# A change to a kernel

A Trainium2 kernel in raw Bass for eight cores. Each change is traced through the code before it is run; then its result is given, and at the end why.

## The inputs

From the reference program:

~~~python
D_MODEL = 1024
BATCH = 16
SEQ = 2048
DEPTH = 2
DEC_BATCH = 128
DEC_SEQ = 8
HEAD_DIM = 64
N_HEADS = D_MODEL // 128
KV_HEADS = N_HEADS // 4
Q_W = N_HEADS * HEAD_DIM
KV_W = KV_HEADS * HEAD_DIM
WINDOW = 128
CHUNK = 128
GM_GROUPS = 4
GM_W = D_MODEL // 2
GM_GW = GM_W // GM_GROUPS
SC_W = D_MODEL // 2
CONV_W = 3
D_FF = 2816
N_BRANCH = 3
IN_COLS = Q_W + 2 * KV_W + 2 * GM_W + 3 * SC_W
ALPHA = (2.0 * DEPTH) ** 0.25
BETA = (8.0 * DEPTH) ** -0.25
LN_EPS = 1e-5
def setup_inputs(seed: int = 0) -> dict:
    key = jax.random.key(seed)
    ks = iter(jax.random.split(key, 32))
    def nrm(shape, scale):
        return jax.random.normal(next(ks), shape, jnp.float32) * scale
    L, D = DEPTH, D_MODEL
    return {
        "x_prompt": nrm((BATCH, SEQ, D), 1.0),
        "x_sample": nrm((DEC_BATCH, DEC_SEQ, D), 1.0),
        "cache_k_win": nrm((L, DEC_BATCH, WINDOW, KV_HEADS, HEAD_DIM), 1.0),
        "cache_v_win": nrm((L, DEC_BATCH, WINDOW, KV_HEADS, HEAD_DIM), 1.0),
        "state_mixconv": nrm((L, DEC_BATCH, CONV_W - 1, SC_W), 1.0),
        "state_ffnconv": nrm((L, DEC_BATCH, CONV_W - 1, 2 * D_FF), 1.0),
        "w_in": nrm((L, D, IN_COLS), D ** -0.5),
        "w_gate": nrm((L, D, N_BRANCH * D), D ** -0.5),
        "b_gate": nrm((L, N_BRANCH * D), 0.1),
        "gmlp_ln_g": 1.0 + nrm((L, GM_W), 0.1),
        "gmlp_ln_b": nrm((L, GM_W), 0.1),
        "gmlp_ws": nrm((L, GM_GROUPS, CHUNK, CHUNK), CHUNK ** -0.5),
        "gmlp_bs": 1.0 + nrm((L, GM_GROUPS, CHUNK), 0.1),
        "mixconv_w": nrm((L, CONV_W, SC_W), CONV_W ** -0.5),
        "attn_sinks": nrm((L, N_HEADS), 0.5),
        "p_attn": nrm((L, Q_W, D), BETA * Q_W ** -0.5),
        "p_gmlp": nrm((L, GM_W, D), BETA * GM_W ** -0.5),
        "p_conv": nrm((L, SC_W, D), BETA * SC_W ** -0.5),
        "w_o": nrm((L, D, D), BETA * D ** -0.5),
        "ln1_g": 1.0 + nrm((L, D), 0.1),
        "ln1_b": nrm((L, D), 0.1),
        "w_up": nrm((L, D, 2 * D_FF), D ** -0.5),
        "ffn_conv_w": nrm((L, CONV_W, 2 * D_FF), CONV_W ** -0.5),
        "ffn_conv_b": nrm((L, 2 * D_FF), 0.02),
        "w_down": nrm((L, D_FF, D), BETA * D_FF ** -0.5),
        "ln2_g": 1.0 + nrm((L, D), 0.1),
        "ln2_b": nrm((L, D), 0.1),
    }
~~~

## The kernel

This version passes the check below. Parts that the changes do not touch are left out, as marked.

~~~python
import numpy as np
from contextlib import ExitStack
import concourse.bass as bass
import concourse.mybir as mybir
from concourse.bass_utils import run_bass_kernel_spmd
F32 = mybir.dt.float32
BF16 = mybir.dt.bfloat16
AF = mybir.ActivationFunctionType
ALU = mybir.AluOpType
D = 1024
DFF = 2816
NUP = 44
L = 2
# ... lines 14 to 28 left out
    def inc(self, *event):
        self.n += self.step
        assert not self.final or self.table[event] == self.n, event
        self.table[event] = self.n
        return self.sem, self.step
    def after(self, *event):
        if self.final:
            return self.sem, self.table[event]
        return self.sem, self.step
# ... lines 38 to 45 left out
    def wait_ge(self, sem, value):
        if self.seen.get(sem.name, 0) < value:
            self.e.wait_ge(sem, value)
            self.seen[sem.name] = value
class Group:
    def __init__(self, gi, kind, b, g, ngrp):
        self.gi, self.kind, self.b, self.g = gi, kind, b, g
        self.prompt = kind == 'p'
        self.nt = 8 if self.prompt else 1
        self.halves = [(0, 512), (512, 512)] if self.prompt else [(0, 128)]
        self.nh = len(self.halves)
# ... lines 57 to 59 left out
def mixer_steps(nt, prompt):
# ... lines 61 to 63 left out
    proj.append(('mc', 0))
    att = []
    if prompt:
        for t in range(nt + 2):
            if t < nt:
                att.append(('score', t))
            if 0 <= t - 1 < nt:
                att.append(('pv', t - 1))
            if 0 <= t - 2 < nt:
                att.append(('tr', t - 2))
    else:
        att.append(('sample', 0))
    out = []
    while proj or att:
        if proj:
            out.append(proj.pop(0))
# ... lines 80 to 92 stand in the diff
    if nt == 1:
        return [(j, which, 0) for j in range(hf * 11, hf * 11 + 11) for which in 'ag']
    late = [(j, which, 1) for j in range(4) for which in 'ag'] if hf == 0 else []
    out = late + [(j, which, h) for j in range(11 if hf else 4, hf * 11 + 10) for which in 'ag' for h in range(2)]
    return out + [(hf * 11 + 10, which, h) for h in range(2) for which in 'ag']
def early(i):
    return i // 2, 'ag'[i % 2], 0
# ... lines 100 to 114 stand in the diff
        self.ngrp = seqlen // 1024
        self.table, self.final = table, final
        self.bank_of = table.setdefault('bank_of', {})
        self.nc = bass.Bass("TRN2", target_bir_lowering=False, dynamic_dma_scratch_size=4096)
        self.groups = []
        for b in range(nseq):
            for g in range(self.ngrp):
                self.groups.append(Group(len(self.groups), 'p', b, g, self.ngrp))
        self.groups.append(Group(len(self.groups), 's', 0, 0, 1))
# ... lines 124 to 170 left out
    def alloc(self, es):
# ... lines 172 to 174 left out
        self.x_tok = sb("x_tok", [128, 8, D], F32)
# ... lines 176 to 184 left out
        self.lnbc = sb("lnbc", [128, 2, 1024], F32)
# ... lines 186 to 215 left out
        self.dve_done = count("dve_done")
        self.pool_done = count("pool_done")
# ... lines 218 to 225 left out
        self.xT_in = [count("xT_in%d" % t, 16) for t in range(8)]
# ... lines 227 to 239 left out
    def make_pieces(self):
        self.pieces = []
        for grp in self.groups:
            for l in range(L):
                first = len(self.pieces)
                def add(parts, pe_event):
                    nel = max(off + k * n for (off, (k, n), _) in parts)
                    self.pieces.append(dict(parts=parts, l=l, pidx=len(self.pieces) - first, nel=nel,
                                            fresh=grp.gi == 0, pe_event=pe_event))
                def win(c0, n):
                    return [(0, (8, n), self.w_in[l, :, c0:c0 + n].rearrange("(k p) c -> p k c", p=128))]
                gi = grp.gi
                add(win(C_Q, 512), ('q', gi, l, 3, grp.nh - 1))
                add(win(C_K, 256), ('v', gi, l, grp.nt - 1))
                add(win(C_GU, 512), ('gu', gi, l, 3))
                add(win(C_GV, 512), ('gv', gi, l, grp.nt - 1))
                add(win(C_SB, 512), ('sb', gi, l, 3))
                end = ('mc', gi, l) if grp.state_out else ('sh', gi, l, 3)
                add(win(C_SC, 512), end)
                add(win(C_SH, 512), end)
                for dp in range(4):
                    for i in range(3):
                        c0 = i * 1024 + dp * 256
                        add([(0, (8, 256), self.w_gate[l, :, c0:c0 + 256].rearrange("(k p) c -> p k c", p=128)),
                             (2048, (4, 256), self.p_br[i][l, :, dp * 256:(dp + 1) * 256].rearrange("(k p) c -> p k c", p=128))],
                            ('br', gi, l, dp, i, 1))
                for ch in range(2):
                    add([(0, (8, 512), self.w_o[l, :, ch * 512:(ch + 1) * 512].rearrange("(k p) c -> p k c", p=128))],
                        ('wo', gi, l, grp.nt - 1))
                for hf in range(2):
                    for (j0, nj) in UP_PIECES[hf]:
                        n = nj * 128
                        end = ('us', gi, l, j0, 'g') if grp.state_out else ('up', gi, l, j0 + nj - 1, 'g', grp.nh - 1)
                        add([(0, (8, n), self.w_up[l, :, j0 * 128:j0 * 128 + n].rearrange("(k p) c -> p k c", p=128)),
# ... lines 274 to 284 left out
    def p_fcb(self, l, col):
        return self.prm[:, l, 36 + col:36 + col + 1]
    def p_fcw(self, l, k, col):
        return self.prm[:, l, 80 + k * 44 + col:80 + k * 44 + col + 1]
# ... lines 289 to 294 stand in the diff
        i = (j % 3) * 4 + (2 if which == 'g' else 0) + h
        return self.tf[:, i, :] if i < 8 else self.macc[:, i - 8, :]
    def tensor(self, e):
        w = Waits(e)
# ... lines 299 to 302 left out
        def take(reader, *tile, banks=1):
            used[0] += used[0] % banks
            b = used[0] % 8
            used[0] += banks
            for i in range(b, b + banks):
                if freed[i] is not None:
                    w.wait_ge(*freed[i])
                freed[i] = reader
            self.bank_of[tile] = b
            return pb[:, b, :] if banks == 1 else pb[:, b:b + 2, :].rearrange("p a b -> p (a b)")
        w.wait_ge(*pool.after('identf'))
        for l in range(L):
            w.wait_ge(*self.prm_in.after(l, 4))
            st = self.tf[:, l, :]
            p = take(dve.after('prm', l), 'prm', l)
            e.transpose(p[:, 0:80], st[0:80, 0:128], self.identf[0:80, 0:80])
            e.transpose(p[:, 80:208], st[0:128, 128:256], self.identf[:])
            e.transpose(p[:, 208:212], st[0:4, 256:384], self.identf[0:4, 0:4]).then_inc(*pe.inc('prm', l))
        def gmlp_prep(grp, l):
# ... lines 322 to 326 left out
            p = take(dve.after('wst', gi, l), 'wst', gi, l)
# ... lines 328 to 331 left out
        def build_xT(grp, n, t):
            w.wait_ge(*self.xT_in[t].after(grp.gi, n))
        def half_major(grp, h, wv, c0, *ev):
            h0, cols = grp.halves[h]
            p = take(self.end_of_use(*ev, h), *ev, h)
            for kc in range(8):
                r = e.matmul(p[:, 0:cols], lhsT=wv[:, kc, c0:c0 + 128], rhs=xT[:, kc, h0:h0 + cols],
                             start=(kc == 0), stop=(kc == 7))
            r.then_inc(*pe.inc(*ev, h))
        def feature_major(grp, n, wv, c0, nk, src, event, readers):
            ps = []
            for h in range(grp.nh):
                ps.append(take(readers[h], *event, h))
            for kc in range(nk):
                for h, (h0, cols) in enumerate(grp.halves):
                    r = e.matmul(ps[h][:, 0:cols], lhsT=wv[:, kc, c0:c0 + 128], rhs=src(kc, h0, cols),
# ... lines 348 to 356 left out
        def gmlp_block(grp, l, t):
# ... lines 358 to 363 left out
            u, c0 = 12 + t // 2, (t % 2) * 512
            p = take(dve.after('sv', gi, l, t), 'gm', gi, l, t)
            for g in range(4):
                r = e.matmul(p[:, g * 128:(g + 1) * 128], lhsT=ar[:, u, c0 + g * 128:c0 + (g + 1) * 128],
                             rhs=self.wst[:, g, :], start=True, stop=True)
            r.then_inc(*pe.inc('gm', gi, l, t))
        def cache_prep(grp, l):
            gi = grp.gi
            w.wait_ge(*self.k_cache_in.after(gi, l, 3))
            for q4 in range(4):
                p = take(act.after('kcT', gi, l, q4), 'kcT', gi, l, q4)
                for j in range(4):
                    r = e.transpose(p[:, j * 128:(j + 1) * 128], self.ckst[:, q4 * 4 + j, :], self.identf[:])
                r.then_inc(*pe.inc('kcT', gi, l, q4))
        def mixer(grp, l):
            gi, nt, nh = grp.gi, grp.nt, grp.nh
# ... lines 380 to 387 stand in the diff
                if what == 'q':
                    w.wait_ge(*self.w_in_slot[n % NSLOT].after(n))
                    half_major(grp, half, wq, (i % 4) * 128, 'q', gi, l, i % 4)
                elif what == 'k':
                    w.wait_ge(*self.w_in_slot[(n + 1) % NSLOT].after(n + 1))
                    half_major(grp, half, wkv, 0, 'k', gi, l)
                else:
# ... lines 395 to 398 left out
                    p = take(end_of_use, 'v', gi, l, i)
# ... lines 400 to 402 left out
            for what, i in mixer_steps(nt, grp.prompt):
                if what == 'gu':
                    w.wait_ge(*self.w_in_slot[n_gu % NSLOT].after(n_gu))
                    feature_major(grp, n_gu, self.wview(n_gu, 0, 8, 512), i * 128, 8, from_x, ('gu', gi, l, i),
                                  [act.after('gu', gi, l, i, h) for h in range(nh)])
                elif what == 'gv':
                    w.wait_ge(*self.w_in_slot[n_gv % NSLOT].after(n_gv))
                    p = take(dve.after('gv_g', gi, l, i), 'gv', gi, l, i)
# ... lines 411 to 413 left out
                elif what == 'sb':
                    w.wait_ge(*self.w_in_slot[n_sb % NSLOT].after(n_sb))
                    feature_major(grp, n_sb, self.wview(n_sb, 0, 8, 512), i * 128, 8, from_x, ('sb', gi, l, i),
                                  [act.after('sb', gi, l, i, h) for h in range(nh)])
# ... lines 418 to 421 left out
                elif what == 'sc':
                    if i == 0 and not grp.prompt:
                        w.wait_ge(*self.smix_in.after(gi, l))
                        p = take(dve.after('u_past', gi, l), 'smix', gi, l)
# ... lines 426 to 429 left out
                    feature_major(grp, n_sc, self.wview(n_sc, 0, 8, 512), i * 128, 8, from_x, ('sc', gi, l, i),
                                  [act.after('sc', gi, l, i, h) for h in range(nh)])
                elif what == 'sh':
                    w.wait_ge(*self.w_in_slot[n_sh % NSLOT].after(n_sh))
                    feature_major(grp, n_sh, self.wview(n_sh, 0, 8, 512), i * 128, 8, from_x, ('sh', gi, l, i),
                                  [dve.after('u', gi, l, i, h) for h in range(nh)])
                elif what == 'mc' and grp.state_out:
                    pc = take(act.after('mc_c', gi, l), 'mc_c', gi, l)
                    ph = take(dve.after('mc', gi, l), 'mc_h', gi, l)
                    token_major(pc, 512, nt - 1, self.wview(n_sc, 0, 8, 512))
                    token_major(ph, 512, nt - 1, self.wview(n_sh, 0, 8, 512)).then_inc(*pe.inc('mc', gi, l))
                elif what == 'score':
                    w.wait_ge(*act.after('k', gi, l, nh - 1))
                    if not grp.first:
                        w.wait_ge(*dve.after('v_carry_in', gi, l))
                    for gI in range(2):
                        for c in ([1] if grp.first and i == 0 else [0, 1]):
                            p = take(act.after('exp', gi, l, i, gI, c), 'score', gi, l, i, gI, c)
# ... lines 448 to 451 left out
                elif what == 'pv':
                    w.wait_ge(*dve.after('v', gi, l, i))
                    w.wait_ge(*dve.after('prob', gi, l, i, 1, 1))
                    ps = [take(dve.after('attn', gi, l, i, gI), 'pv', gi, l, i, gI) for gI in range(2)]
# ... lines 456 to 463 left out
                elif what == 'tr':
                    attn_tr(grp, l, i)
                elif what == 'sample':
                    attention_sample(grp, l)
        def attn_tr(grp, l, t):
            gi = grp.gi
            w.wait_ge(*dve.after('attn', gi, l, t, 1))
            p = take(act.after('attnT', gi, l, t), 'attnT', gi, l, t)[:].bitcast(BF16)
# ... lines 472 to 474 left out
        def attention_sample(grp, l):
# ... lines 476 to 478 left out
            for gI in range(2):
                lo, hi = gI * 64, (gI + 1) * 64
                p = take(act.after('exp0', gi, l, gI), 'score0', gi, l, gI)
# ... lines 482 to 487 left out
            ps = [take(act.after('o0', gi, l, hq, 1), 'pv0', gi, l, hq) for hq in range(2)]
# ... lines 489 to 495 left out
            for gI in range(2):
                lo, hi = gI * 64, (gI + 1) * 64
                p = take(act.after('exp', gi, l, 0, gI, 1), 'score', gi, l, 0, gI, 1)
# ... lines 499 to 503 left out
            ps = [take(dve.after('attn', gi, l, 0, gI), 'pv', gi, l, 0, gI) for gI in range(2)]
# ... lines 505 to 512 left out
        def sample_ffn_prep(grp, l):
            gi = grp.gi
            for q in range(11):
                w.wait_ge(*self.sffn_in[q % 2].after(gi, l, q))
                p = take(dve.after('stT', gi, l, q), 'stT', gi, l, q)
# ... lines 518 to 520 left out
        def merge(grp, l):
            gi, nt, nh = grp.gi, grp.nt, grp.nh
            n = self.piece(gi, l, 7)
            for dp in range(4):
                for i in range(3):
# ... lines 526 to 528 left out
                    for d2 in range(2):
                        ev = (gi, l, dp, i, d2)
                        feature_major(grp, n, wg, d2 * 128, 8, from_x, ('gate',) + ev, [act.after('gate', *ev, h) for h in range(nh)])
                        if i == 0:
                            w.wait_ge(*act.after('attnT', gi, l, nt - 1))
                        elif i == 1:
                            w.wait_ge(*dve.after('gm', gi, l, nt - 1))
                        else:
                            w.wait_ge(*dve.after('conv', gi, l, 3, nh - 1))
                        feature_major(grp, n, wp, d2 * 128, 4, lambda kc, h0, cols: ar[:, i * 4 + kc, h0:h0 + cols],
                                      ('br',) + ev, [dve.after('gated', *ev, h) for h in range(nh)])
                    n += 1
        def wo(grp, l):
            gi, nt = grp.gi, grp.nt
            n = self.piece(gi, l, 19)
            w.wait_ge(*dve.after('merged', gi, l, 6, grp.nh - 1))
# ... lines 545 to 547 left out
            for t in range(nt):
                p = take(dve.after('x1', gi, l, t), 'wo', gi, l, t, banks=2)
# ... lines 550 to 552 left out
                for ch, kc in order:
                    if kc == 7:
                        w.wait_ge(*dve.after('merged', gi, l, 7, grp.nh - 1))
# ... lines 556 to 558 left out
        def ffn(grp, l):
            gi, nt, nh = grp.gi, grp.nt, grp.nh
            n = self.piece(gi, l, 21)
            def up(j, which, h):
                k, (j0, nj) = next((k, pc) for k, pc in enumerate(UP_PIECES[0] + UP_PIECES[1]) if pc[0] <= j < pc[0] + pc[1])
                w.wait_ge(*self.w_in_slot[(n + k) % NSLOT].after(n + k))
                for t in range(4 * h, min(4 * h + 4, nt)):
                    build_xT(grp, 2 * l + 1, t)
                wv = self.wview(n + k, 0 if which == 'a' else 8 * nj * 128, 8, nj * 128)
                half_major(grp, h, wv, (j - j0) * 128, 'up', gi, l, j, which)
                if grp.state_out and (j, which, h) == (j0 + nj - 1, 'g', nh - 1):
                    for part in 'ag':
                        p = take(act.after('us', gi, l, j0, part), 'us', gi, l, j0, part)
                        wv = self.wview(n + k, 0 if part == 'a' else 8 * nj * 128, 8, nj * 128)
                        token_major(p, nj * 128, nt - 1, wv).then_inc(*pe.inc('us', gi, l, j0, part))
            def down(p, hf, t, js):
                for ch in range(2):
                    for jl in js:
                        r = e.matmul(p[:, ch * 512:(ch + 1) * 512], lhsT=ar[:, 11 + jl, t * 128:(t + 1) * 128],
                                     rhs=ar[:, jl, ch * 512:(ch + 1) * 512], start=(jl == 0), stop=(jl == 10))
# ... lines 579 to 601 stand in the diff
                gmlp_prep(grp, 0)
            for l in range(L):
                if not grp.prompt:
                    cache_prep(grp, l)
                mixer(grp, l)
# ... lines 607 to 620 left out
    def scalar(self, e):
# ... lines 622 to 628 left out
            return self.pb[:, b:b + 2, :].rearrange("p a b -> p (a b)")
        for i in range(4):
            w.wait_ge(*self.const_in.after('sinks'))
            e.activation(self.E[:, i, :], tf[:, 2 * i:2 * i + 2, :].rearrange("p a b -> p (a b)"), AF.Exp).then_inc(*act.inc('E', i))
        e.activation(self.esink[:], self.esink[:], AF.Exp).then_inc(*act.inc('esink'))
# ... lines 634 to 639 stand in the diff
            gi = grp.gi
            w.wait_ge(*pool.after('ln', gi, n, t, 'out'))
            if t >= 4:
# ... lines 643 to 650 stand in the diff
                scale_x(grp, n, t)
            elif what == 'c':
                cast_x(grp, n, t)
        def evict(grp, unit, *ev):
# ... lines 655 to 657 left out
        def root(*ev):
            w.wait_ge(*dve.after(*ev, 'var'))
            st = self.lnst[:, ev[-1] % 4, :]
            e.activation(st[:, 14:15], st[:, 13:14], AF.Sqrt, bias=EPS, scale=1.0).then_inc(*act.inc(*ev, 'std'))
        def mixer(grp, l):
# ... lines 663 to 671 left out
            for what, i in qkv_order(nt, True, l == 0):
# ... lines 673 to 677 left out
                elif what == 'k':
# ... lines 679 to 685 left out
                elif what != 'v':
# ... lines 687 to 693 left out
            for what, i in mixer_steps(nt, grp.prompt):
                if what == 'gu':
                    evict(grp, 4 + i, 'gu', gi, l, i)
                elif what == 'gv':
# ... lines 698 to 701 left out
                elif what == 'sb':
                    evict(grp, 8 + i, 'sb', gi, l, i)
                elif what == 'sc':
# ... lines 705 to 709 left out
                elif what == 'mc' and grp.state_out:
# ... lines 711 to 713 left out
                elif what == 'score':
# ... lines 715 to 721 left out
                elif what == 'tr':
                    attn_tr(grp, l, i)
                elif what == 'sample':
# ... lines 725 to 744 left out
        def merge(grp, l):
# ... lines 746 to 748 left out
            for dp in range(4):
                for i in range(3):
                    for d2 in range(2):
                        ev = (gi, l, dp, i, d2)
                        w.wait_ge(*pe.after('gate', *ev))
                        for h, (h0, cols) in enumerate(grp.halves):
# ... lines 755 to 757 left out
                                         bias=self.p_bg(l, i * 8 + dp * 2 + d2), scale=1.0).then_inc(*act.inc('gate', *ev, h))
                            order.append((*ev, h))
                            k += 1
        def ffn(grp, l):
# ... lines 762 to 768 stand in the diff
                    w.wait_ge(*pool.after('edge1', gi, l, j, 'g', h))
                else:
                    w.wait_ge(*dve.after('tap0', gi, l, j, 'g', h))
                if not grp.prompt:
# ... lines 773 to 779 stand in the diff
                w.wait_ge(*pe.after('up', gi, l, j, which, h))
                p = ps('up', gi, l, j, which, h)
                if j >= 3:
                    w.wait_ge(*pool.after('h', gi, l, j - 3, h))
                elif j == 2 and nxt:
                    w.wait_ge(*pe.after('wst', nxt[0].gi, nxt[1]))
                    if not nxt[0].prompt:
                        w.wait_ge(*dve.after('gbias', nxt[0].gi, nxt[1]))
                e.activation(self.ff_slot(j, which, h)[:, 0:cols], p[:, 0:cols], AF.Identity,
                             bias=self.p_fcb(l, col), scale=w2).then_inc(*act.inc('tap2', gi, l, j, which, h))
                if grp.prompt and not (grp.last and h == 1):
                    if h == 1 and not grp.first:
                        w.wait_ge(*pool.after('edge1', gi, l, j, which, 0))
                    elif h == 0 and not grp.first:
                        w.wait_ge(*pool.after('edge1', gi - 1, l, j, which, 1))
                    edge = self.upc[:, l, col, (grp.g * 2 + h) % 2, :]
                    e.activation(edge[:, 0:2], p[:, cols - 2:cols], AF.Identity, bias=0.0, scale=w0)
# ... lines 797 to 805 stand in the diff
                        stg = self.stg0 if part == 'a' else self.stg1
                        w.wait_ge(*pe.after('us', gi, l, j0, part))
                        w.wait_ge(*self.stage_before['us' + part, gi, l, j0])
                        e.copy(stg[:, 0:nj * 128], ps('us', gi, l, j0, part)[:, 0:nj * 128]).then_inc(
                            *act.inc('us', gi, l, j0, part))
            for hf in range(2):
                if hf == 0 and nt > 1:
                    for what, i in steps(UP_ACT):
                        if what == 'i':
                            up(*early(i))
                        else:
                            norm_step(grp, 2 * l + 1, what, i)
                for item in up_rest(nt, hf):
                    up(*item)
# ... lines 820 to 835 stand in the diff
        w = Waits(e)
        pe, act, dve, pool = self.pe_done, self.act_done, self.dve_done, self.pool_done
        ar, tb, tf, macc, uT = self.ar, self.tb, self.tf, self.macc, self.uT
        def ps(*tile):
# ... lines 840 to 862 left out
        def gmlp_prep(grp, l):
# ... lines 864 to 867 left out
            e.tensor_tensor(self.wst[:], ps('wst', gi, l)[:].rearrange("p (g t) -> p g t", g=4),
                            self.maskt[:, mi, :].unsqueeze(1).to_broadcast([128, 4, 128]), ALU.mult).then_inc(*dve.inc('wst', gi, l))
        def row_stats(src, nchunk, *ev):
            st = self.lnst[:, ev[-1] % 4, :]
            for c in range(nchunk):
                r = e.bn_stats(st[:, c * 6:(c + 1) * 6], src[:, c * 512:(c + 1) * 512])
            r.then_inc(*dve.inc(*ev, 'bn'))
            w.wait_ge(*dve.after(*ev, 'bn'))
            e.bn_aggr(st[:, 12:14], st[:, 0:6 * nchunk]).then_inc(*dve.inc(*ev, 'var'))
            return st
        def inverse(*ev):
            st = self.lnst[:, ev[-1] % 4, :]
            w.wait_ge(*act.after(*ev, 'std'))
            e.reciprocal(st[:, 15:16], st[:, 14:15]).then_inc(*dve.inc(*ev, 'rstd'))
        def ln_rows(grp, n, t):
            gi = grp.gi
            x = self.x_tok[:, t, :]
            if t >= 4:
                w.wait_ge(*act.after('ln', gi, n, t - 4, 'scaled'))
            st = row_stats(x, 2, 'ln', gi, n, t)
            w.wait_ge(*self.ln_in.after(gi, n, 1))
# ... lines 889 to 894 stand in the diff
            w.wait_ge(*self.gbs_in.after(gi, l))
            sv = tf[:, 6 + t % 2, :] if grp.prompt else tf[:, 3, :]
            e.tensor_tensor(sv, ps('gm', gi, l, t)[:, 0:512], self.gbias[:].rearrange("p g t -> p (g t)"), ALU.add).then_inc(
                *dve.inc('sv', gi, l, t))
            w.wait_ge(*dve.after('sv', gi, l, t))
            w.wait_ge(*act.after('gu', gi, l, 3, min(t // 4, grp.nh - 1)))
            gu = ar[:, 4:8, t * 128:(t + 1) * 128]
            e.tensor_tensor(gu, gu, sv.rearrange("p (g t) -> p g t", g=4), ALU.mult).then_inc(*dve.inc('gm', gi, l, t))
        def conv_chunk(grp, l, c):
            gi = grp.gi
            for h, (h0, cols) in enumerate(grp.halves):
# ... lines 906 to 917 left out
                e.tensor_scalar(tmp, u2, self.p_mixw(l, 2, c), None, ALU.mult).then_inc(*dve.inc('cv2', gi, l, c, h))
                w.wait_ge(*dve.after('cv2', gi, l, c, h))
                e.scalar_tensor_tensor(tmp, u1, self.p_mixw(l, 1, c), tmp, ALU.mult, ALU.add).then_inc(*dve.inc('cv1', gi, l, c, h))
                w.wait_ge(*dve.after('cv1', gi, l, c, h))
                e.scalar_tensor_tensor(tmp, u0, self.p_mixw(l, 0, c), tmp, ALU.mult, ALU.add).then_inc(*dve.inc('cv0', gi, l, c, h))
                w.wait_ge(*dve.after('cv0', gi, l, c, h))
                w.wait_ge(*act.after('sb', gi, l, c, h))
                e.tensor_tensor(sbv, sbv, tmp, ALU.mult).then_inc(*dve.inc('conv', gi, l, c, h))
        def mixer(grp, l):
            gi, nt, nh = grp.gi, grp.nt, grp.nh
# ... lines 928 to 938 left out
            for what, i in mixer_steps(nt, grp.prompt):
                if what == 'gv':
                    w.wait_ge(*pe.after('gv', gi, l, i))
                    p = ps('gv', gi, l, i)[:, 0:512]
                    st = row_stats(p, 1, 'gv', gi, l, i)
                    inverse('gv', gi, l, i)
                    w.wait_ge(*dve.after('gv', gi, l, i, 'rstd'))
# ... lines 946 to 949 left out
                    e.scalar_tensor_tensor(tmp, p, st[:, 12:13], self.glnbc[:, 0, :], ALU.subtract, ALU.mult).then_inc(
# ... lines 951 to 953 left out
                    e.scalar_tensor_tensor(out, tmp, st[:, 15:16], self.glnbc[:, 1, :], ALU.mult, ALU.add).then_inc(
# ... lines 955 to 957 left out
                elif what == 'sb':
# ... lines 959 to 962 left out
                elif what == 'sc' and i == 0:
# ... lines 964 to 968 left out
                    elif grp.first:
# ... lines 970 to 973 left out
                elif what == 'sh':
                    w.wait_ge(*pe.after('sh', gi, l, i))
                    for h, (h0, cols) in enumerate(grp.halves):
# ... lines 977 to 984 left out
                        e.tensor_tensor(dst, src, scv, ALU.mult).then_inc(*dve.inc('u', gi, l, i, h))
                    conv_chunk(grp, l, i)
                elif what == 'mc':
# ... lines 988 to 990 left out
                    if grp.state_out:
# ... lines 992 to 995 left out
                        e.tensor_tensor(self.stg1[:, :], ps('mc_h', gi, l)[:, 0:512], tf[:, 2, :], ALU.mult).then_inc(*dve.inc('mc', gi, l))
                elif what == 'score':
# ... lines 998 to 1000 left out
                elif what == 'pv':
                    attn_norm(grp, l, i)
                elif what == 'sample':
# ... lines 1004 to 1012 left out
        def prob(t, table, gI, exp_event, event):
            w.wait_ge(*act.after(*exp_event))
            e.tensor_tensor(t, t, self.E[:, table, gI * 512:(gI + 1) * 512], ALU.mult).then_inc(*dve.inc(*event))
        def attn_norm(grp, l, t):
# ... lines 1017 to 1021 left out
            for gI in range(2):
                e.tensor_tensor(sc[:, gI * 4:(gI + 1) * 4].unsqueeze(2), pv[gI][:, :, 64:65],
                                self.esink[:, l, gI * 4:(gI + 1) * 4].unsqueeze(2), ALU.add).then_inc(*dve.inc('den', gi, l, t, gI))
# ... lines 1025 to 1027 left out
            for gI in range(2):
                e.tensor_tensor(tb[:, 8 + t % 2, gI * 256:(gI + 1) * 256].rearrange("p (h d) -> p h d", h=4), pv[gI][:, :, 0:64],
                                sc[:, 8 + gI * 4:8 + (gI + 1) * 4].unsqueeze(2).to_broadcast([128, 4, 64]), ALU.mult
                                ).then_inc(*dve.inc('attn', gi, l, t, gI))
        def merge(grp, l):
# ... lines 1033 to 1035 left out
            for dp in range(4):
                for i in range(3):
                    for d2 in range(2):
# ... lines 1039 to 1041 left out
                        for h, (h0, cols) in enumerate(grp.halves):
# ... lines 1043 to 1049 left out
                            if i == 0:
                                e.tensor_tensor(mac, p, gate, ALU.mult).then_inc(*dve.inc('gated', *ev, h))
                                continue
# ... lines 1053 to 1055 left out
                            e.tensor_tensor(tmp, p, gate, ALU.mult).then_inc(*dve.inc('gated', *ev, h))
# ... lines 1057 to 1059 left out
                            e.tensor_tensor(out, mac, tmp, ALU.add).then_inc(*dve.inc(*done))
        def wo(grp, l):
            gi, nt = grp.gi, grp.nt
            w.wait_ge(*dve.so_far())
            for t in range(nt):
                w.wait_ge(*pe.after('wo', gi, l, t))
                if l == 0:
                    w.wait_ge(*self.x_in[t].after('x', gi))
                x = self.x_tok[:, t, :]
                e.scalar_tensor_tensor(x, x, ALPHA, ps2('wo', gi, l, t), ALU.mult, ALU.add).then_inc(*dve.inc('x1', gi, l, t))
                w.wait_ge(*dve.after('x1', gi, l, t))
                ln_rows(grp, 2 * l + 1, t)
        def taps(grp, l, j, which, h):
            gi = grp.gi
            cols = grp.halves[h][1]
            col = j if which == 'a' else 22 + j
            w0, w1 = self.p_fcw(l, 0, col), self.p_fcw(l, 1, col)
            w.wait_ge(*pe.after('up', gi, l, j, which, h))
            ev = (gi, l, j, which, h)
            p = ps('up', *ev)[:, 0:cols]
            c0 = self.ff_slot(j, which, h)[:, 0:cols]
            w.wait_ge(*act.after('tap2', *ev))
            if grp.prompt:
                if not (grp.last and h == 1):
                    w.wait_ge(*act.after('edge', *ev))
                e.scalar_tensor_tensor(c0[:, 1:cols], p[:, 0:cols - 1], w1, c0[:, 1:cols], ALU.mult, ALU.add).then_inc(*dve.inc('tap1', *ev))
                w.wait_ge(*dve.after('tap1', *ev))
                e.scalar_tensor_tensor(c0[:, 2:cols], p[:, 0:cols - 2], w0, c0[:, 2:cols], ALU.mult, ALU.add).then_inc(*dve.inc('tap0', *ev))
            else:
                c0 = c0.rearrange("p (s j) -> p s j", j=8)
                p = p.rearrange("p (s j) -> p s j", j=8)
                cy = self.stT[:, col, :, :]
                e.scalar_tensor_tensor(c0[:, :, 1:8], p[:, :, 0:7], w1, c0[:, :, 1:8], ALU.mult, ALU.add).then_inc(*dve.inc('tap1', *ev))
                w.wait_ge(*dve.after('tap1', *ev))
                e.scalar_tensor_tensor(c0[:, :, 2:8], p[:, :, 0:6], w0, c0[:, :, 2:8], ALU.mult, ALU.add).then_inc(*dve.inc('tap0', *ev))
                w.wait_ge(*dve.after('tap0', *ev))
                e.scalar_tensor_tensor(c0[:, :, 0:1], cy[:, :, 1:2], w1, c0[:, :, 0:1], ALU.mult, ALU.add).then_inc(*dve.inc('past1', *ev))
                w.wait_ge(*dve.after('past1', *ev))
                e.scalar_tensor_tensor(c0[:, :, 0:2], cy[:, :, 0:2], w0, c0[:, :, 0:2], ALU.mult, ALU.add).then_inc(*dve.inc('past0', *ev))
        def ffn(grp, l):
            gi, nt = grp.gi, grp.nt
            for hf in range(2):
# ... lines 1102 to 1104 left out
                for t in range(nt):
                    w.wait_ge(*pe.after('dn', gi, l, hf, t))
                    x = self.x_tok[:, t, :]
                    p = ps2('dn', gi, l, hf, t)
                    if hf == 0:
                        w.wait_ge(*pool.after('ln', gi, 2 * l + 1, t, 'out'))
                        e.scalar_tensor_tensor(x, x, ALPHA, p, ALU.mult, ALU.add).then_inc(*dve.inc('x2', gi, l, hf, t))
                    else:
                        e.tensor_tensor(x, x, p, ALU.add).then_inc(*dve.inc('x2', gi, l, hf, t))
                        w.wait_ge(*dve.after('x2', gi, l, hf, t))
# ... lines 1115 to 1123 left out
        for grp in self.groups:
# ... lines 1125 to 1136 left out
    def pool(self, e):
# ... lines 1138 to 1144 left out
        def load(n):
# ... lines 1146 to 1149 left out
            if n >= NSLOT:
                w.wait_ge(*pe.after(*self.pieces[n - NSLOT]['pe_event']))
                if self.pieces[n - NSLOT]['fresh']:
                    w.wait_ge(*self.w_saved[s].after(self.pieces[n - NSLOT]['l'], self.pieces[n - NSLOT]['pidx']))
            if pc['fresh']:
# ... lines 1155 to 1163 left out
        def load_wd(grp, l, hf):
# ... lines 1165 to 1167 left out
            else:
                w.wait_ge(*pe.after('dn', gi, l, 0, grp.nt - 1))
# ... lines 1170 to 1181 left out
        def load_xb(gi, t):
# ... lines 1183 to 1185 left out
            if t >= 5:
                w.wait_ge(*self.xT_in[t - 5].after(gi, 0))
            elif gi > 0:
                for t2 in range(self.groups[gi - 1].nt):
                    w.wait_ge(*self.xT_in[t2].after(gi - 1, 2 * L - 1))
            r0 = grp.g * 1024 + t * 128
            src = self.xp[grp.b, r0:r0 + 128, :] if grp.prompt else self.xs
            e.dma_start(out=self.x_bf16(0, t), in_=src).then_inc(*self.xb_in[t % 5].inc(gi, t))
        def ln_out(grp, n, t):
# ... lines 1195 to 1201 stand in the diff
                *pool.inc('ln', gi, n, t, 'out'))
        load(0)
        for t in range(5):
            load_xb(0, t)
# ... lines 1206 to 1209 left out
        for grp in self.groups:
            gi, nh = grp.gi, grp.nh
            for l in range(L):
# ... lines 1213 to 1215 left out
                load_wd(grp, l, 0)
                for t in range(grp.nt):
                    ln_out(grp, 2 * l + 1, t)
                for i in range(19, 21):
# ... lines 1220 to 1227 stand in the diff
                        w.wait_ge(*pool.after('edge1', gi, l, j, 'g', h))
                    if not grp.prompt:
                        w.wait_ge(*dve.after('past0', gi, l, j, 'a', h))
# ... lines 1231 to 1236 stand in the diff
                        c0 = self.ff_slot(j, which, h)
                        edge = self.upc[:, l, col, 1 - (grp.g * 2 + h) % 2, :]
                        w.wait_ge(*dve.after('tap0', *ev))
                        e.tensor_tensor(c0[:, 0:2], c0[:, 0:2], edge[:, 0:2], ALU.add).then_inc(*pool.inc('edge0', *ev))
# ... lines 1241 to 1249 stand in the diff
                        product(*item)
                        if item[0] in ends and item[1:] == ('g', nh - 1):
                            load(n + NSLOT)
                            n += 1
                    while pend:
                        finish()
# ... lines 1256 to 1264 left out
    def sync(self, e):
# ... lines 1266 to 1273 left out
        for l in range(L):
            st = tf[:, l, :]
            w.wait_ge(*act.after('E', 0))
            e.dma_start(out=st[0:24, 0:128], in_=self.b_gate[l]).then_inc(*self.prm_in.inc(l, 0))
            e.dma_start(out=st[24:36, 0:128], in_=self.mixw[l]).then_inc(*self.prm_in.inc(l, 1))
            e.dma_start(out=st[36:80, 0:128], in_=self.fcb[l]).then_inc(*self.prm_in.inc(l, 2))
            e.dma_start(out=st[0:128, 128:256], in_=self.fcw[l, 0:128, :]).then_inc(*self.prm_in.inc(l, 3))
            e.dma_start(out=st[0:4, 256:384], in_=self.fcw[l, 128:132, :]).then_inc(*self.prm_in.inc(l, 4))
            w.wait_ge(*self.prm_in.after(l, 4))
        def save(n):
            if n >= len(self.pieces) or not self.pieces[n]['fresh']:
# ... lines 1285 to 1289 left out
        def save_wd(grp, l, hf):
            if grp.gi:
                return
            w.wait_ge(*self.wd_in.after(0, l, hf))
            for i, (u0, u1) in enumerate(((0, 6), (6, 11))):
                e.dma_start(out=self.scr_wd[l, hf, :, u0 * 1024:u1 * 1024],
# ... lines 1296 to 1302 stand in the diff
            e.dma_start_transpose(out=self.xT[:, :, t * 128:(t + 1) * 128], in_=self.x_bf16(n, t)).then_inc(
                *self.xT_in[t].inc(gi, n))
        def gmlp_prep(grp, l):
            gi = grp.gi
            if gi or l:
                pg, pl = (gi, l - 1) if l else (gi - 1, L - 1)
                w.wait_ge(*dve.after('merged', pg, pl, 7, self.groups[pg].nh - 1))
# ... lines 1310 to 1321 left out
        def ln_load(gi, n, g_ap, b_ap):
            if n > 1 or gi:
                pg, pn = (gi, n - 1) if n > 1 else (gi - 1, 4)
                w.wait_ge(*pool.after('ln', pg, pn, self.groups[pg].nt - 1, 'out'))
            e.dma_start(out=self.lnbc[:, 0, :], in_=g_ap.partition_broadcast(128)).then_inc(*self.ln_in.inc(gi, n, 0))
            e.dma_start(out=self.lnbc[:, 1, :], in_=b_ap.partition_broadcast(128)).then_inc(*self.ln_in.inc(gi, n, 1))
# ... lines 1328 to 1372 left out
        def ffn(grp, l):
            gi, nt = grp.gi, grp.nt
            n = self.piece(gi, l, 21)
            for hf in range(2):
# ... lines 1377 to 1395 left out
                if hf == 1 and l == L - 1:
                    nxt = self.groups[gi + 1] if gi + 1 < len(self.groups) else None
                    if nxt:
                        w.wait_ge(*pe.after('up', gi, l, 21, 'g', grp.nh - 1))
                        for t in range(min(nxt.nt, 5)):
                            transpose_x(nxt, 0, t)
                    for t in range(nt):
                        w.wait_ge(*pool.after('ln', gi, 4, t, 'out'))
                        if grp.prompt:
                            r0 = grp.g * 1024 + t * 128
                            e.dma_start(out=self.y_p[grp.b, r0:r0 + 128, :], in_=self.x_tok[:, t, :]).then_inc(*self.y_out[t].inc(gi))
                        else:
                            e.dma_start(out=self.y_s, in_=self.x_tok[:, 0, :]).then_inc(*self.y_out[0].inc(gi))
                        if nxt and (nxt.prompt or t == 0):
                            w.wait_ge(*self.y_out[t].after(gi))
                            src = self.xs
                            if nxt.prompt:
                                r0 = nxt.g * 1024 + t * 128
                                src = self.xp[nxt.b, r0:r0 + 128, :]
# ... lines 1415 to 1426 left out
        for grp in self.groups:
# ... lines 1428 to 1452 left out
    def stage_order(self):
        self.stage_before = {}
        last0 = last1 = None
        for grp in self.groups:
            if not grp.state_out:
                continue
# ... lines 1459 to 1537 left out
def run_cores(inp, ncores, nseq, seqlen):
# ... lines 1539 to 1544 left out
    for i in range(ncores):
# ... lines 1546 to 1552 left out
        in_maps.append(m)
# ... lines 1554 to 1575 left out
~~~

## The check

Each version is built for the chip and then run in the instruction-level simulator with its race detector on. The run must end, and the outputs must be finite and agree with the reference within bounds. A version can fail by a data race, a semaphore race, a deadlock, NaN or inf, wrong values, a read of memory that it has not written, or a refusal by the build. The simulator fills memory that was never written with NaN and refuses most reads of bytes that still belong to an earlier tile.

## Change 1, to the kernel above

~~~diff
--- before.py
+++ after.py
@@ -80,13 +80,12 @@
         if att:
             out.append(att.pop(0))
     return out
-WO_ACT = 'r0 s0 r1 s1 c0 r2 s2 c1 e0 r3 s3 c2 e1 r4 c3 s4 e2 r5 e3 s5'
-UP_PE = 'i0 i1 T4 i2 T5 i3 i4 T6 i5 T7 i6 i7'
-UP_ACT = 'i0 c4 r6 e4 s6 r7 c5 s7 i1 e5 i2 c6 e6 c7 i3 e7 i4 i5 i6 i7'
-DN_ACT = 'r0 s0 r1 s1 r2 s2 c0 r3 s3 e0 c1 r4 s4 e1 c2 r5 s5 e2 c3 r6 s6 e3 c4'
-QKV_PE = 'q0 q1 T5 q2 q3 T6 k0 T7 v0 v1 v2 v3'
-QKV_ACT = 'e4 q0 c5 r7 q1 s7 e5 q2 c6 q3 e6 c7 k0 e7'
-END_ACT = 'r0 s0 e0 r1 s1 e1 r2 s2 e2 r3 s3 e3 r4 s4 e4 r5 s5 e5 r6 s6 e6 e7 r7 s7'
+WO_ACT = 'r0 s0 r1 s1 c0 r2 s2 c1 r3 s3 c2 r4 c3 s4 r5 s5 c4 r6 s6'
+UP_ACT = 'i0 r7 c5 i1 c6 i2 s7 i3 i4 i5 i6 i7'
+DN_ACT = 'r0 s0 r1 s1 c0 r2 s2 c1 r3 s3 c2 r4 c3 s4 r5 s5 c4 r6 s6'
+QKV_PE = 'q0 q1 q2 q3 k0 v0 v1 v2 v3'
+QKV_ACT = 'q0 c5 r7 q1 c6 q2 s7 q3 k0'
+END_ACT = 'r0 s0 r1 s1 r2 s2 r3 s3 r4 s4 r5 s5 r6 s6 r7 s7'
 def steps(text):
     return [(x[0], int(x[1])) for x in text.split()]
 def up_rest(nt, hf):
@@ -100,15 +99,12 @@
 def qkv_order(nt, act, fresh):
     if nt == 1:
         return [('q', 0), ('q', 1), ('q', 2), ('q', 3), ('k', 0), ('v', 0)]
-    if fresh:
-        out = steps('q0 q1 q2 q3 k0 v0 v1 v2 v3')
-    else:
-        out = steps(QKV_ACT if act else QKV_PE)
+    out = steps(QKV_ACT if act and not fresh else QKV_PE)
     return out + steps('q4 q5 q6 q7 k1 v4 v5 v6 v7')
 def up_order(nt, hf):
     if nt == 1 or hf:
         return up_rest(nt, hf)
-    return [early(i) for what, i in steps(UP_PE) if what == 'i'] + up_rest(nt, hf)
+    return [early(i) for i in range(8)] + up_rest(nt, hf)
 class Prog:
     def __init__(self, nseq, seqlen, table, final):
         self.nseq, self.seqlen = nseq, seqlen
@@ -289,6 +285,8 @@
     def x_bf16(self, n, t):
         i = (t % (4 if n else 5)) * 2
         return self.tb[:, i:i + 2, :].rearrange("p a b -> p (a b)")
+    def cast_on_vector(self, grp, n, t):
+        return t == grp.nt - 1 and n < 2 * L
     def end_of_use(self, what, *ev):
         return self.dve_done.after('tap0', *ev) if what == 'up' else self.act_done.after(what, *ev)
     def ff_slot(self, j, which, h):
@@ -380,8 +378,6 @@
             n = self.piece(gi, l, 0)
             wq, wkv = self.wview(n, 0, 8, 512), self.wview(n + 1, 0, 8, 256)
             for what, i in qkv_order(nt, False, l == 0):
-                if what == 'T':
-                    continue
                 half = i if what == 'k' else i // 4
                 for t in range(4 * half, min(4 * half + 4, nt)):
                     build_xT(grp, 2 * l, t)
@@ -579,23 +575,18 @@
                 return r
             for hf in range(2):
                 if hf == 0 and nt > 1:
-                    for what, i in steps(UP_PE):
-                        if what == 'i':
-                            up(*early(i))
+                    for i in range(8):
+                        up(*early(i))
                 for item in up_rest(nt, hf):
                     up(*item)
                 w.wait_ge(*self.wd_in.after(gi, l, hf))
-                w.wait_ge(*pool.after('h', gi, l, hf * 11 + 9, nh - 1))
-                ps = [take(dve.after('x2', gi, l, hf, t), 'dn', gi, l, hf, t, banks=2) for t in range(min(nt, 2))]
-                for t in range(min(nt, 2)):
-                    down(ps[t], hf, t, range(10))
                 for t in range(nt):
+                    p = take(dve.after('x2', gi, l, hf, t), 'dn', gi, l, hf, t, banks=2)
+                    if t == 0:
+                        w.wait_ge(*pool.after('h', gi, l, hf * 11 + 8, 0))
+                        down(p, hf, t, range(9))
                     w.wait_ge(*pool.after('h', gi, l, hf * 11 + 10, min(t // 4, nh - 1)))
-                    if t < 2:
-                        r = down(ps[t], hf, t, [10])
-                    else:
-                        p = take(dve.after('x2', gi, l, hf, t), 'dn', gi, l, hf, t, banks=2)
-                        r = down(p, hf, t, range(11))
+                    r = down(p, hf, t, range(9, 11) if t == 0 else range(11))
                     r.then_inc(*pe.inc('dn', gi, l, hf, t))
         for grp in self.groups:
             if grp.gi == 0:
@@ -634,6 +625,8 @@
         def scale_x(grp, n, t):
             gi = grp.gi
             w.wait_ge(*dve.after('ln', gi, n, t, 'rstd'))
+            if self.cast_on_vector(grp, n, t):
+                w.wait_ge(*dve.after('xb', gi, n, t))
             e.activation(self.x_tok[:, t, :], self.x_tok[:, t, :], AF.Identity, bias=0.0, scale=self.lnst[:, t % 4, 15:16]).then_inc(
                 *act.inc('ln', gi, n, t, 'scaled'))
         def cast_x(grp, n, t):
@@ -643,8 +636,6 @@
                 w.wait_ge(*self.xT_in[t - 4].after(gi, n))
             e.copy(self.x_bf16(n, t), self.x_tok[:, t, :]).then_inc(*act.inc('xb', gi, n, t))
         def norm_step(grp, n, what, t):
-            if t >= grp.nt:
-                return
             if what == 'r':
                 root('ln', grp.gi, n, t)
             elif what == 's':
@@ -762,7 +753,7 @@
             gi, nt, nh = grp.gi, grp.nt, grp.nh
             pend = []
             def finish():
-                j, h = pend.pop(0)
+                j, h, _ = pend.pop(0)
                 h0, cols = grp.halves[h]
                 full = self.ff_slot(j, 'g', h)[:, 0:cols]
                 if grp.prompt and not (grp.first and h == 0):
@@ -773,7 +764,9 @@
                     w.wait_ge(*dve.after('past0', gi, l, j, 'g', h))
                 e.activation(full, full, AF.Silu).then_inc(*act.inc('silu', gi, l, j, h))
             nxt = self.after_layer(grp, l)
+            n_up = [0]
             def up(j, which, h):
+                n_up[0] += 1
                 h0, cols = grp.halves[h]
                 col = j if which == 'a' else 22 + j
                 w0, w1, w2 = (self.p_fcw(l, k, col) for k in range(3))
@@ -797,9 +790,9 @@
                     e.activation(edge[:, 2:3], p[:, cols - 1:cols], AF.Identity, bias=0.0, scale=w1).then_inc(
                         *act.inc('edge', gi, l, j, which, h))
                 if which == 'g':
-                    pend.append((j, h))
-                    while len(pend) > 2:
-                        finish()
+                    pend.append((j, h, n_up[0]))
+                while pend and pend[0][2] <= n_up[0] - 2:
+                    finish()
                 j0, nj = next(pc for pc in UP_PIECES[0] + UP_PIECES[1] if pc[0] <= j < pc[0] + pc[1])
                 if grp.state_out and (j, which, h) == (j0 + nj - 1, 'g', grp.nh - 1):
                     for part in 'ag':
@@ -820,16 +813,16 @@
                 while pend:
                     finish()
                 if hf == 1 and l < L - 1:
-                    for what, i in steps(DN_ACT if nt > 1 else 'r0 s0 c0 e0'):
+                    for what, i in steps(DN_ACT if nt > 1 else 'r0 s0'):
                         norm_step(grp, 2 * l + 2, what, i)
                 elif hf == 1:
-                    for what, i in steps(END_ACT):
+                    for what, i in steps(END_ACT if nt > 1 else 'r0 s0'):
                         norm_step(grp, 2 * L, what, i)
         for grp in self.groups:
             for l in range(L):
                 mixer(grp, l)
                 merge(grp, l)
-                for what, i in steps(WO_ACT if grp.prompt else 'r0 s0 c0 e0'):
+                for what, i in steps(WO_ACT if grp.prompt else 'r0 s0'):
                     norm_step(grp, 2 * l + 1, what, i)
                 ffn(grp, l)
     def vector(self, e):
@@ -889,6 +882,12 @@
             w.wait_ge(*dve.after('ln', gi, n, t, 'var'))
             e.scalar_tensor_tensor(x, x, st[:, 12:13], self.lnbc[:, 0, :], ALU.subtract, ALU.mult).then_inc(*dve.inc('ln', gi, n, t, 'g'))
             inverse('ln', gi, n, t)
+            if self.cast_on_vector(grp, n, t):
+                w.wait_ge(*dve.after('ln', gi, n, t, 'rstd'))
+                if t >= 4:
+                    w.wait_ge(*self.xT_in[t - 4].after(gi, n))
+                e.scalar_tensor_tensor(self.x_bf16(n, t), x, st[:, 15:16], self.lnbc[:, 1, :], ALU.mult, ALU.add).then_inc(
+                    *dve.inc('xb', gi, n, t))
         def gmlp_block(grp, l, t):
             gi = grp.gi
             w.wait_ge(*pe.after('gm', gi, l, t))
@@ -1195,7 +1194,7 @@
             gi = grp.gi
             x = self.x_tok[:, t, :]
             w.wait_ge(*act.after('ln', gi, n, t, 'scaled'))
-            if t + 1 < grp.nt and t != 3:
+            if t + 1 < grp.nt and t not in (3, 6):
                 w.wait_ge(*dve.after('ln', gi, n, t + 1, 'g'))
             w.wait_ge(*self.ln_in.after(gi, n, 1))
             e.tensor_tensor(x, x, self.lnbc[:, 1, :], ALU.add).then_inc(
@@ -1220,8 +1219,9 @@
                     load(n + i + NSLOT)
                 n += 21
                 pend = []
+                n_up = [0]
                 def finish():
-                    j, h = pend.pop(0)
+                    j, h, _ = pend.pop(0)
                     h0, cols = grp.halves[h]
                     w.wait_ge(*act.after('silu', gi, l, j, h))
                     if grp.prompt and not (grp.first and h == 0):
@@ -1231,6 +1231,9 @@
                     e.tensor_tensor(ar[:, 11 + j % 11, h0:h0 + cols], self.ff_slot(j, 'a', h)[:, 0:cols],
                                     self.ff_slot(j, 'g', h)[:, 0:cols], ALU.mult).then_inc(*pool.inc('h', gi, l, j, h))
                 def product(j, which, h):
+                    n_up[0] += 1
+                    while pend and pend[0][2] <= n_up[0] - 3:
+                        finish()
                     col = j if which == 'a' else 22 + j
                     ev = (gi, l, j, which, h)
                     if grp.prompt and not (grp.first and h == 0):
@@ -1241,9 +1244,7 @@
                         w.wait_ge(*pool.after('edge0', *ev))
                         e.tensor_tensor(c0[:, 0:1], c0[:, 0:1], edge[:, 2:3], ALU.add).then_inc(*pool.inc('edge1', *ev))
                     if which == 'g':
-                        pend.append((j, h))
-                        while len(pend) > 2:
-                            finish()
+                        pend.append((j, h, n_up[0]))
                 ends = [j0 + nj - 1 for j0, nj in UP_PIECES[0] + UP_PIECES[1]]
                 for hf in range(2):
                     for item in up_order(grp.nt, hf):
@@ -1296,7 +1297,9 @@
                             in_=self.ar[:, u0:u1, :].rearrange("p u c -> p (u c)")).then_inc(*self.wd_saved[i].inc(l, hf))
         def transpose_x(grp, n, t):
             gi = grp.gi
-            if n:
+            if self.cast_on_vector(grp, n, t) and n:
+                w.wait_ge(*dve.after('xb', gi, n, t))
+            elif n:
                 w.wait_ge(*act.after('xb', gi, n, t))
             else:
                 w.wait_ge(*self.xb_in[t % 5].after(gi, t))
~~~

### Trace

1. Hunks in order.
 - Schedules: `e` tokens and `T` tokens go; `c7` and, for one-tile groups, `c0` go. `i`, `r`, `s` and `c` tokens are reordered.
 - `qkv_order`, `up_order`: same lists through new text.
 - `cast_on_vector`: true for the last tile when n < 4.
 - PE mixer and `ffn`: the `T` skip is gone; `dn` takes one two-bank PSUM tile at a time, t = 0 split into jl 0..8 and 9..10.
 - Scalar: `scale_x` waits for vector `xb`; the `t >= grp.nt` guard goes; `pend` holds a count.
 - Vector: `ln_rows` writes `x_bf16` (tb) for the last tile, with event `xb`.
 - Pool: `ln_out` omits the `g` wait at t = 6; `pend` uses counts.
 - Sync: `transpose_x` waits on vector `xb` for that tile.

2. Schedule coverage. `norm_step` has branches only for r, s and c, so `e` did nothing. For n = 1 and 3, WO_ACT holds r0..r6, s0..s6, c0..c4; UP_ACT adds r7, c5, c6, s7. Every r and s occurs once, and c7 is the vector's. DN_ACT with QKV_ACT gives the same set for n = 2. END_ACT has r0..r7 and s0..s7, with no cast; n = 4 is not below 2 * L, so the vector casts none either. One-tile groups get `r0 s0` everywhere, so the lost guard has nothing to reject. The scalar list q0 q1 q2 q3 k0 follows the PE order. Nothing is dropped or doubled.

3. Value of the new cast. `x` holds (x − mean)·g after event `g`. The new operation computes x·`st[:, 15:16]` + `lnbc[:, 1, :]`, the same expression as scale followed by pool's add. `w.wait_ge(*dve.after('ln', gi, n, t, 'rstd'))` precedes it. That count lies above `g` on the same counter, so both same-engine reads are covered. The Trainium skill's VectorE page warns that the drain alone does not make such a read safe; this wait supplies the required semaphore. `lnbc` is covered by `w.wait_ge(*self.ln_in.after(gi, n, 1))`. Operands are SBUF tensors with a per-partition scalar, written to SBUF; legal.

4. Can the scalar overwrite `x` while the vector reads it? `scale_x` works in place on `x_tok`, and now waits `dve.after('xb', gi, n, t)`. Closed. Can `ln_load` overwrite `lnbc` under the new read? It waits for pool `out` of the last tile; that waits for `scaled`, which waits for `xb`. The chain is complete for t = 7 and for the sample tile 0.

5. Is the tb slot free? For t = 7, n > 0: i = (7 % 4)·2 = 6, tb 6..7, shared with t = 3. `w.wait_ge(*self.xT_in[t - 4].after(gi, n))` is a full DMA count on transpose 3, which followed act `xb` 3. For the sample tile 0 (tb 0..1) there is no such wait. Its earlier transpose was awaited by PE in `build_xT` before the matmuls, and the vector reaches `ln_rows` only after `pe.after('wo', ...)` or `pe.after('dn', ...)`. PE matmuls complete in program order, so older tb readers on PE are finished too. Older scalar accesses are covered by `inverse`, which waits for this tile's `std` on a strict FIFO engine. No unordered pair is visible.

6. Transpose and its consumer. `transpose_x` waits `dve.after('xb', gi, n, t)` when n is nonzero; n = 0 falls through to `xb_in`. The xT columns it overwrites were read by PE before `wo`/`dn`, upstream of the vector's `xb`. Next-group `load_xb` waits for all tiles' `xT_in` at n = 3, so tb reuse follows the read.

7. Does the vector block in a cycle at tile 7? It needs std 7 and transpose 3. Scalar emits r7 after i0, or after q0 in the next mixer. i0 needs only the first half: xT tiles 0..3, from c0..c3. Bank reuse for it needs `x1` or `x2`, which precede `ln_rows` for that tile. c3 needs pool out 3, which needs scaled 3; t = 3 has no `g` wait. c4 needs out 4 and g5; r5 and s5 come before c4. c5 needs g6, which the vector issues before it waits for std 6. c6 does not need g7 now. s7 comes after i2, or q2, none of which need out 7. Then `xb` 7 releases s7. The path is acyclic. The omitted wait at t = 6 protected tile 7's `x`, a different tile, and lnbc row 0, still covered by step 4.

8. Scalar and pool pending queues, prompt half 0. Indices: (0,a)=1, (0,g)=2, ..., (3,g)=8; late h = 1 items 9..16; j = 4..9 fill 17..40; j = 10 fills 41..44. Scalar issues silu of item a at index a+2 or earlier than the next item. Pool forms `h` at the start of index a+3.
 - First trip: (0,g) is 2; scalar silus at i3 (index 4), pool finishes at (2,a), index 5. Scalar's (3,a), index 7, needs `h(0,0)`: pool reaches 5 from taps at indices at most 4. Fine.
 - Middle: (7,a,0), index 29, needs `h(4,0)`, item 19, available from pool index 22. Fine.
 - Last: (10,a,0), index 41, needs `h(7,0)`, item 31. Fine.

9. Can edge waits close a loop with those queues? Scalar's (4,a,1), index 18, would wait `edge1(4,a,0)` at pool 17 in a group neither first nor last (none here). Pool at 17 first finishes items up to 14, whose silu came by scalar index 16. In general scalar at m needs pool at m−1 at the latest, which needs silus from scalar index m−2. Silu at m needs pool edge at m−2. Neither waits forward. Both queues drain at each half's end (`while pend: finish()`), so the unreset `n_up` is harmless in the second half. For the sample, (j,a) is 2j+1 and needs `h(j−3)`, item 2j−4, formed at pool index 2j−1. Pool loads wait for PE `up`/`us` of an item already reached; `us` needs scalar only up to that item.

10. The down projection. At t = 0 PE waits `h(hf*11+8, 0)` and reads jl 0..8, columns 0..127. Pool's counter runs in order, and all late early-tile half-0 products precede that event. Then `h(hf*11+10, 0)` comes after (9,0) and (9,1), covering jl 9..10. Tiles 1..3 use half 0, tiles 4..7 wait for half 1. `start=(jl == 0)` and `stop=(jl == 10)` occur once per channel half. The two channel halves are different 2 KiB banks, so the accumulation interrupted after jl 8 is not cleared by the other half's start; the Trainium skill's PSUM page limits that clearing to one bank. The bank take waits for `x2` or the earlier reader, and vector looks up the same tile name. Fewer tiles held ahead only loosens pressure.

11. Remaining names: `dve` is in use in sync (`dve.after('merged', ...)`) and scalar already. The vector `xb` event is incremented exactly for the tiles whose waits name it: last tile, n = 1, 2, 3. The left-out scalar mixer lines that dispatch c, r and s cannot be read here, but keep their token kinds.

12. No fault found. The riskiest access is the vector's write of tb 6..7 for tile 7, with its in-place neighbour in `scale_x`. It is closed by `self.xT_in[t - 4].after(gi, n)` before it and the `xb` wait after it. The forecast is a pass, with remaining doubt in unseen tb users.

Verdict before the run: it passes the check (chance of passing: 83 in 100).

### Result

The version failed with a data race.

~~~text
RaceCondition: Single-core race (core 0)
READ(x_tok) without proper synchronization with prior op WRITE(x_tok) which is Pool instruction #1980, but this READ is only synchronized with Pool instructions through #1979.
Prior Instruction I-49082 :  PL TensorTensor out=[dt.float32@x_tok_set:[[8192, 128], [1, 1024]]] in=[dt.float32@x_tok_set:[[8192, 128], [1, 1024]], dt.float32@lnbc_set+1024:[[2048, 128], [1, 1024]]] op=AluOpType.add  update:S[pool_done]++1
Current Instruction I-44568 : DVE TensorScalarPtr out=[dt.float32@x_tok_set:[[8192, 128], [1, 1024]]] in=[dt.float32@x_tok_set:[[8192, 128], [1, 1024]], 1.4142135623730951, dt.float32@pb_set:[[4096, 128], [1, 1024]]] op0=AluOpType.mult reverse0=False op1=AluOpType.add reverse1=False apply_transpose=False is_tensor_scalar_addr=False is_scalar_tensor_tensor=True is_tensor_tensor_scan=False negate_second_output=False  update:S[dve_done]++1
~~~

## Trying a fix

The vector engine reads tile 0 of `x_tok` (no offset, factor 1.4142) while Pool #1980, `ln_out`'s add of `lnbc` row 1, is unordered before it; DVE knows Pool only through #1979. `x2` at hf 0 waits for `out`, so this is `x1` in `wo` at l = 1, after n = 2. Formerly its order ran `out`, scalar `xb`, transpose, PE, `x1`. `cast_on_vector` moves the last tile's `xb` before `scaled` and `out`, cutting that chain. A prompt's tile 7 is still covered: `ln_load` for n = 3 waits for `out` 7, and `ln_rows` of tile 0 waits for `ln_in`. The sample's last tile is also its first, so its `x1` precedes that wait. `wo` must wait for the n = 2 `out` itself; delaying the transpose would undo the early cast.

~~~diff
--- before.py
+++ after.py
@@ -1065,4 +1065,6 @@
                 if l == 0:
                     w.wait_ge(*self.x_in[t].after('x', gi))
+                else:
+                    w.wait_ge(*pool.after('ln', gi, 2 * l, t, 'out'))
                 x = self.x_tok[:, t, :]
                 e.scalar_tensor_tensor(x, x, ALPHA, ps2('wo', gi, l, t), ALU.mult, ALU.add).then_inc(*dve.inc('x1', gi, l, t))
~~~

The new wait names exactly the Pool write that `x1` reads and overwrites, for the sample and for every prompt tile. It adds no increment and no memory. It should not deadlock: `out` needs only `scaled` and n = 2 events issued before this `wo`, and `ln_rows` already depends on the last `out` through `ln_load`. The remaining risk is a second order lost with the scalar cast, such as a `tb` user in a left-out line, hidden by this message. Chance of passing: 85 in 100.

The patched version passed the check.

The pass confirms the missing order at `x1`, and the patch cures it; the patched version was not run on a chip. For prompt tiles the wait adds no order; the sample's `x1` can no longer overlap `out`. The try's "delaying the transpose would undo the early cast" is false: a wait in `transpose_x` would leave the vector's cast where it is and hold back its use. No other printed reader of `x_tok` shows the slip: `x2` at hf 0 and the store of the output already wait for `out`.

## Why change 1 failed

The rule is the Trainium skill's overview's: engines run independently, and unsynchronised access to shared memory is a real hazard. Before the change, `c0` supplied the order through `cast_x`'s wait for `out`; `x1` had none of its own. A late add could lose the residual's beta or the `x1` result on a chip, though a whole mixer lies between; not run.

The trace in hindsight. No step visited `wo`'s read of `x_tok`. Step 2 treated the token removal as a matter of coverage ("Nothing is dropped or doubled"), without listing the wait that left with `c0`: `w.wait_ge(*pool.after('ln', gi, n, t, 'out'))` in `cast_x`. Step 4 checked only the scalar overwrite and `lnbc`, and step 6 followed the transpose chain without noticing that it no longer passes through pool.

Step 5's "No unordered pair is visible" was asserted about tb but reads as a wider clearance, and step 12 named tb as the riskiest access.

Before tile 0's read the printed `wo` waits on vector's own count (`dve.so_far()`), on `pe.after('wo', ...)` and, only for l == 0, on `x_in`; the `ffn` branch carries an explicit `out` wait, which shows the need. Taking nt = 1 and l = 1 would have exposed it.

Step 7's statement that the omitted t = 6 wait "protected tile 7's `x`" has no support: pool writes only tile 6 there. The deadlock counts in steps 8 and 9 agree with the patched version's pass.

To carry over. When an operation is moved or dropped and a wait goes with it, follow every later access, read or write, that relied on that wait, also through transposes and matmuls. Do it separately for the one-tile group, where no earlier tile's wait can stand in.
